# A change to a kernel

A Trainium2 kernel in Tile. Each change is traced through the code before it is run; then its result is given, and at the end why.

## The reference

~~~python
import jax, jax.numpy as jnp
from jax import lax
import numpy as np
D_MODEL = 1024
BATCH = 1
SEQ = 512
DEPTH = 2
DEC_BATCH = 8
DEC_SEQ = 4
PAST_LEN = 4096
PAGE_SIZE = 128
N_MIXERS = 2
N_CONV_LAYERS = (DEPTH + 1) // 2
N_RET_LAYERS = DEPTH // 2
CONV_WIDTH = 3
N_HEADS = 4
QK_DIM = D_MODEL
HEAD_DK = QK_DIM // N_HEADS
V_DIM = 2 * D_MODEL
HEAD_DV = V_DIM // N_HEADS
RET_IN = 2 * QK_DIM + 2 * V_DIM
CHUNK = 128
D_FF = -(-8 * D_MODEL // (3 * 256)) * 256
RMS_EPS = 1e-6
GN_EPS = 1e-6
ROPE_BASE = 10000.0
kernel_name = "hybrid_shortconv_retention_decode_step"
def rmsnorm(x, g):
    xf = x.astype(jnp.float32)
    y = xf * lax.rsqrt(jnp.mean(xf * xf, axis=-1, keepdims=True) + RMS_EPS)
    return (y * g.astype(jnp.float32)).astype(x.dtype)
def swiglu(x, w_gate, w_up, w_down):
    return (jax.nn.silu(x @ w_gate) * (x @ w_up)) @ w_down
def short_conv_mixer(x, buf, w_in, w_conv, w_out):
    L = x.shape[1]
    b, c, h = jnp.split(x @ w_in, 3, axis=-1)
    u = c * h
    full = jnp.concatenate([buf.astype(u.dtype), u], axis=1)
    y = sum(w_conv[j] * full[:, j:j + L] for j in range(CONV_WIDTH))
    out = (b * y) @ w_out
    return out, full[:, -(CONV_WIDTH - 1):]
def rotary(x, pos):
    half = x.shape[-1] // 2
    inv = ROPE_BASE ** (-jnp.arange(half, dtype=jnp.float32) / half)
    ang = pos.astype(jnp.float32)[:, None] * inv[None, :]
    cos, sin = jnp.cos(ang), jnp.sin(ang)
    xf = x.astype(jnp.float32)
    x1, x2 = xf[..., :half], xf[..., half:]
    return jnp.concatenate([x1 * cos - x2 * sin, x1 * sin + x2 * cos], axis=-1).astype(x.dtype)
def retention_chunkwise(q, k, v, s0):
    B, H, L, _ = q.shape
    C = L if L <= CHUNK else CHUNK
    n = L // C
    dt = q.dtype
    log_g = jnp.log(1.0 - 2.0 ** (-5.0 - jnp.arange(H, dtype=jnp.float32)))
    idx = jnp.arange(C, dtype=jnp.float32)
    diff = idx[:, None] - idx[None, :]
    decay = jnp.where(diff[None] >= 0, jnp.exp(jnp.maximum(diff, 0.0)[None] * log_g[:, None, None]), 0.0).astype(dt)
    cross_w = jnp.exp((idx[None] + 1.0) * log_g[:, None]).astype(dt)
    state_w = jnp.exp((C - 1.0 - idx[None]) * log_g[:, None]).astype(dt)
    chunk_decay = jnp.exp(C * log_g).astype(dt)
    def to_chunks(t):
        return jnp.moveaxis(t.reshape(B, H, n, C, t.shape[-1]), 2, 0)
    def step(S, qkv):
        qc, kc, vc = qkv
        scores = jnp.einsum('bhid,bhjd->bhij', qc, kc) * decay
        inner = jnp.einsum('bhij,bhjv->bhiv', scores, vc)
        cross = jnp.einsum('bhid,bhdv->bhiv', qc, S) * cross_w[:, :, None]
        S_new = S * chunk_decay[:, None, None] + jnp.einsum('bhjd,bhjv->bhdv', kc * state_w[:, :, None], vc)
        return S_new, inner + cross
    S, o = lax.scan(step, s0.astype(dt), (to_chunks(q), to_chunks(k), to_chunks(v)))
    o = jnp.moveaxis(o, 0, 2).reshape(B, H, L, v.shape[-1])
    return o, S
def retention_mixer(x, s0, pos, w_in, gn_g, w_out):
    B, L, _ = x.shape
    z = x @ w_in
    q, k, v, g = jnp.split(z, [QK_DIM, 2 * QK_DIM, 2 * QK_DIM + V_DIM], axis=-1)
    q = q.reshape(B, L, N_HEADS, HEAD_DK).transpose(0, 2, 1, 3)
    k = k.reshape(B, L, N_HEADS, HEAD_DK).transpose(0, 2, 1, 3)
    v = v.reshape(B, L, N_HEADS, HEAD_DV).transpose(0, 2, 1, 3)
    q = rotary(q, pos)
    k = rotary(k, pos) * (HEAD_DK ** -0.5)
    o, S = retention_chunkwise(q, k, v, s0)
    of = o.astype(jnp.float32)
    mu = jnp.mean(of, axis=-1, keepdims=True)
    var = jnp.mean(jnp.square(of - mu), axis=-1, keepdims=True)
    of = (of - mu) * lax.rsqrt(var + GN_EPS)
    of = of.transpose(0, 2, 1, 3).reshape(B, L, V_DIM) * gn_g.astype(jnp.float32)
    out = (jax.nn.silu(g) * of.astype(x.dtype)) @ w_out
    return out, S
def trunk(x, conv_bufs, ret_states, pos, norm_mix, norm_ffn, conv_w_in, conv_w, conv_w_out,
          ret_w_in, ret_gn, ret_w_out, ffn_w_gate, ffn_w_up, ffn_w_down, final_norm):
    new_conv, new_ret = [], []
    for i in range(DEPTH):
        j = i // N_MIXERS
        h = rmsnorm(x, norm_mix[i])
        if i % N_MIXERS == 0:
            m, st = short_conv_mixer(h, conv_bufs[j], conv_w_in[j], conv_w[j], conv_w_out[j])
            new_conv.append(st)
        else:
            m, st = retention_mixer(h, ret_states[j], pos, ret_w_in[j], ret_gn[j], ret_w_out[j])
            new_ret.append(st)
        x = x + m
        x = x + swiglu(rmsnorm(x, norm_ffn[i]), ffn_w_gate[i], ffn_w_up[i], ffn_w_down[i])
    return rmsnorm(x, final_norm), jnp.stack(new_conv), jnp.stack(new_ret)
def setup_inputs(seed: int = 0) -> dict:
    key = jax.random.key(seed)
    ks = jax.random.split(key, 16)
    nrm = jax.random.normal
    D = D_MODEL
    return {
        "x_prompt": nrm(ks[0], (BATCH, SEQ, D), jnp.float32),
        "x_sample": nrm(ks[1], (DEC_BATCH, DEC_SEQ, D), jnp.float32),
        "state_conv": nrm(ks[2], (N_CONV_LAYERS, DEC_BATCH, CONV_WIDTH - 1, D), jnp.float32),
        "state_ret": 0.5 * nrm(ks[3], (N_RET_LAYERS, DEC_BATCH, N_HEADS, HEAD_DK, HEAD_DV), jnp.float32),
        "norm_mix": 1.0 + 0.02 * nrm(ks[4], (DEPTH, D), jnp.float32),
        "norm_ffn": 1.0 + 0.02 * nrm(ks[5], (DEPTH, D), jnp.float32),
        "conv_w_in": nrm(ks[6], (N_CONV_LAYERS, D, 3 * D), jnp.float32) * D ** -0.5,
        "conv_w": nrm(ks[7], (N_CONV_LAYERS, CONV_WIDTH, D), jnp.float32) * CONV_WIDTH ** -0.5,
        "conv_w_out": nrm(ks[8], (N_CONV_LAYERS, D, D), jnp.float32) * D ** -0.5,
        "ret_w_in": nrm(ks[9], (N_RET_LAYERS, D, RET_IN), jnp.float32) * D ** -0.5,
        "ret_gn": 1.0 + 0.02 * nrm(ks[10], (N_RET_LAYERS, V_DIM), jnp.float32),
        "ret_w_out": nrm(ks[11], (N_RET_LAYERS, V_DIM, D), jnp.float32) * V_DIM ** -0.5,
        "ffn_w_gate": nrm(ks[12], (DEPTH, D, D_FF), jnp.float32) * D ** -0.5,
        "ffn_w_up": nrm(ks[13], (DEPTH, D, D_FF), jnp.float32) * D ** -0.5,
        "ffn_w_down": nrm(ks[14], (DEPTH, D_FF, D), jnp.float32) * D_FF ** -0.5,
        "final_norm": 1.0 + 0.02 * nrm(ks[15], (D,), jnp.float32),
    }
def reference(x_prompt, x_sample, state_conv, state_ret, norm_mix, norm_ffn, conv_w_in, conv_w,
              conv_w_out, ret_w_in, ret_gn, ret_w_out, ffn_w_gate, ffn_w_up, ffn_w_down, final_norm):
    Bp, Lp, _ = x_prompt.shape
    Ls = x_sample.shape[1]
    conv0 = jnp.zeros((N_CONV_LAYERS, Bp, CONV_WIDTH - 1, D_MODEL), x_prompt.dtype)
    ret0 = jnp.zeros((N_RET_LAYERS, Bp, N_HEADS, HEAD_DK, HEAD_DV), x_prompt.dtype)
    pos_p = jnp.arange(Lp, dtype=jnp.float32)
    pos_s = PAST_LEN + jnp.arange(Ls, dtype=jnp.float32)
    w = (norm_mix, norm_ffn, conv_w_in, conv_w, conv_w_out, ret_w_in, ret_gn, ret_w_out,
         ffn_w_gate, ffn_w_up, ffn_w_down, final_norm)
    y_prompt, conv_prompt, ret_prompt = trunk(x_prompt, conv0, ret0, pos_p, *w)
    y_sample, conv_sample, ret_sample = trunk(x_sample, state_conv, state_ret, pos_s, *w)
    return (y_prompt, y_sample, conv_prompt, conv_sample, ret_prompt, ret_sample)
_drawn_inputs = setup_inputs
def setup_inputs(seed=0):
    import zlib
    import numpy as np
    out = dict(_drawn_inputs(seed))
    spreads = {}
    factors = {'norm_ffn': 3.157, 'ret_gn': 7.439, 'final_norm': 2.848}
    for name, (base, spread) in spreads.items():
        noise = np.random.default_rng([zlib.crc32(name.encode()), seed]).standard_normal(out[name].shape)
        drawn = base * np.exp(spread * noise) if base else spread * noise
        out[name] = __import__('jax').numpy.asarray(drawn.astype(out[name].dtype))
    for name, factor in factors.items():
        out[name] = (out[name] * factor).astype(out[name].dtype)
    return out
~~~

## The kernel

This version passes the check below. Parts that the changes do not touch are left out, as marked.

~~~python
from contextlib import ExitStack
import concourse.bass as bass
import concourse.tile as tile
from concourse import mybir
from concourse._compat import with_exitstack
F32 = mybir.dt.float32
F32R = mybir.dt.float32r
AF = mybir.ActivationFunctionType
ALU = mybir.AluOpType
P = 128
D = 1024
KT = D // P
SEQ = 512
NB = 8
DS = 4
NS = NB * DS
NSLOT = NB * (2 + DS)
T = SEQ + NS
TS = NSLOT + SEQ
HT = T // 2
NH = 4
DV = 512
# ... lines 23 to 25 left out
KP = KT // 2
GROUP = 3
PAST = 4096
EPS = 1e-6
# ... lines 30 to 35 left out
MADE = [0, 4, 2, 6, 3, 7, 1, 5]
# ... lines 37 to 41 left out
def hybrid_decode_kernel(ctx: ExitStack, tc: tile.TileContext, a: dict, o: dict):
    nc = tc.nc
    const = ctx.enter_context(tc.tile_pool(name="const", bufs=1))
    resid = ctx.enter_context(tc.tile_pool(name="resid", bufs=1))
    wts = ctx.enter_context(tc.tile_pool(name="wts", bufs=3))
    uid = [0]
    def nm(s):
        uid[0] += 1
        return f"{s}_{uid[0]}"
    ps = ctx.enter_context(tc.tile_pool(name="ps", bufs=2, space=bass.MemoryType.PSUM))
    kinds, at = ["m"], [0]
    def wide(kind):
        kinds[0], at[0] = kind, 0
    def psum():
        kind = kinds[0][at[0] % len(kinds[0])]
        at[0] += 1
# ... lines 58 to 62 left out
    def half(pt, hf):
        return pt[hf] if isinstance(pt, list) else pt[:, hf, :]
    def each(fn, pt, *aps):
        if isinstance(pt, list):
            for hf in range(2):
                fn(pt[hf][:, :HT], *[ap[:, hf, :] for ap in aps])
# ... lines 69 to 73 left out
    mask_s, ident, mean_w = rest[:, :NS], rest[:, NS : NS + P], rest[:, NS + P :]
    mask_r = cb[:, 1312:]
    columns = [(mask_p, slice(0, 512)), (where_p, slice(800, 1312)), (mask_r, slice(1312, NCONST)), (rest, slice(512, 800))]
# ... lines 77 to 82 left out
    def g_mix(layer, kt):
        return vec[:, layer * KT + kt : layer * KT + kt + 1]
    def g_ffn(layer, kt):
        return vec[:, 16 + layer * KT + kt : 16 + layer * KT + kt + 1]
# ... lines 87 to 92 left out
    x = [resid.tile([P, T], F32, tag=f"x{k}", name=f"x{k}") for k in range(KT)]
    parts = resid.tile([P, 2 * KT, T], F32R, tag="parts", name="parts")
    xh, xl = [[parts[:, i * KT + k, :] for k in range(KT)] for i in range(2)]
    blocks_of_parts = parts.rearrange("p a (b c) -> p (a b) c", b=2)
    sqacc = resid.tile([P, T], F32, tag="sqacc", name="sqacc")
    sqlast = resid.tile([P, T], F32, tag="sqlast", name="sqlast")
    R = resid.tile([P, 2, HT], F32, tag="R", name="R")
    rN = resid.tile([P, 6], F32, tag="rN", name="rN")
# ... lines 101 to 103 left out
    def parts2(n, pool=None, tags=("wh", "wl")):
        return [(pool or wts).tile([P, n], F32R, tag=t, name=nm(t)) for t in tags]
    def load_piece(src, n, parts=False, sw=None, keep=None, adding=False):
        if sw is None:
            w = wts.tile([P, n], F32, tag="w", name=nm("w"))
            wh, wl = parts2(n)
        else:
            w = sw.tile([P, n], F32, tag="w2", name=nm("w2"))
            wh, wl = parts2(n, sw, ("h2", "l2"))
        def load(c=slice(0, n), queue=nc.sync):
            last_load[0] = queue.dma_start(w[:, c], src[:, c])
        def parted(c=slice(0, n)):
            if adding:
                return (split_adding if adding is True else mixed)(wh, wl, w, src)
            return split(wh[:, c], wl[:, c], w[:, c])
        if keep is not None:
            keep.append(w)
        if parts:
            return wh, wl, load, parted
        load()
        parted()
        return wh, wl
    last_product = [None]
    def mm3(out, lh, ll, rh, rl, start, stop):
        nc.tensor.matmul(out, lh, rh, start=start, stop=False, skip_group_check=True)
        nc.tensor.matmul(out, lh, rl, start=False, stop=False, skip_group_check=True)
        last_product[0] = nc.tensor.matmul(out, ll, rh, start=False, stop=stop, skip_group_check=True)
    def project(pt, wh, wl, off, ah, al, first=True, last=True, ks=None, hfs=(0, 1), weave=iter(())):
        ks = list(ks or range(len(ah)))
        for k in ks:
            c = slice(off + k * P, off + (k + 1) * P)
            for i, (w, act) in enumerate(((wh, ah), (wh, al), (wl, ah))):
                for hf in hfs:
                    last_product[0] = nc.tensor.matmul(
                        half(pt, hf)[:, :HT],
                        w[:, c],
                        act[k][:, hf * HT : (hf + 1) * HT],
                        start=(first and k == ks[0] and i == 0),
                        stop=(last and k == ks[-1] and i == 2),
                    )
            next(weave, None)
    last_low, last_minus, last_mixed = [None], [None], [None]
    def halves(t):
        return t.rearrange("p (a b) -> p a b", a=2)
    def split(dh, dl, src):
        h = nc.scalar.activation(dh, src, AF.Copy)
        last_low[0] = nc.vector.tensor_sub(dl, src, dh.bitcast(F32))
        return h
    def split_adding(dh, dl, w, src=None):
        src = w if src is None else src
        nc.scalar.activation(dh, w, AF.Copy)
        last_minus[0] = nc.scalar.activation(dl, dh.bitcast(F32), AF.Copy, scale=-1.0)
        nc.gpsimd.dma_start(like(dl, src), src, accum_op=ALU.add)
    def like(t, src):
        return t.rearrange("p (s c) -> p s c", s=2) if len(src.shape) > len(t.shape) else t
    last_x = [None, None]
    def split_x(kt, gain, c=slice(0, T)):
        h = last_x[0] = nc.scalar.activation(xh[kt][:, c], x[kt][:, c], AF.Copy, scale=gain)
        last_x[1] = nc.vector.scalar_tensor_tensor(
            xl[kt][:, c], x[kt][:, c], gain, xh[kt][:, c].bitcast(F32), op0=ALU.mult, op1=ALU.subtract
# ... lines 164 to 175 stand in the diff
            (add or nc.gpsimd).tensor_tensor(sqacc[:, c], sqacc[:, c], sq[:, c], op=ALU.add)
    def rsqrt(out, var, n, eps=None):
        if eps is None:
            nc.vector.tensor_scalar_add(out, var, EPS)
        else:
            nc.vector.tensor_add(out, var, eps)
        nc.gpsimd.tensor_tensor(out, out, expo[: out.shape[0], :n], op=ALU.pow)
    def spread(out, tt, lo, hi):
        return nc.tensor.matmul(
            out, rN[:, tt : tt + 1].to_broadcast([P, P]), ident[:, lo:hi], start=True, stop=True, skip_group_check=True
        )
    def rms_scale(sample=False, pt=None, rest=4):
        n = 6 if sample else 5
        pt = pt or psum()
        ms = half(pt, 0)[:, 496:502]
        cols = [slice(tt * P, (tt + 1) * P) for tt in range(4)] + [slice(T - P, T), slice(SEQ, T)]
        for tt in range(n):
            lhs = sqacc[:, cols[tt]]
            if tt == 5:
                lhs = sqlast[:, :P]
                nc.vector.tensor_copy(
                    lhs.rearrange("p (g c) -> p g c", c=NS),
                    sqacc[:, SEQ:].unsqueeze(1).to_broadcast([P, P // NS, NS]),
                )
            nc.tensor.matmul(ms[:, tt : tt + 1], lhs, mean_w[:, 0:1], start=True, stop=True)
            if tt < n - 1:
                yield
        rsqrt(rN[:, :n], ms[:, :n], n)
        for _ in range(rest):
            yield
        for tt, hf, at, lo, hi in (
            (0, 0, 0, 0, P), (1, 0, P, 0, P), (2, 0, 2 * P, 0, HT - 2 * P),
            (2, 1, 0, HT - 2 * P, P), (3, 1, 3 * P - HT, 0, P), (4, 1, SEQ - HT, P - NS, P),
        ):
            spread(half(pt, hf)[:, at : at + hi - lo], tt, lo, hi)
        each(lambda p, r: nc.scalar.activation(r, p, AF.Copy), pt, R)
    def drain(steps):
        for _ in steps:
            pass
    last_residual = [None]
    def residual(kt, pt):
        def add(p, xk):
            last_residual[0] = nc.vector.tensor_add(xk, xk, p)
        each(add, pt, halves(x[kt]))
# ... lines 220 to 228 left out
    def mixed(wh, wl, w, src):
        n = w.shape[1] // 2
        nc.scalar.activation(wh, w, AF.Copy)
        last_mixed[0] = nc.vector.tensor_sub(wl[:, :n], w[:, :n], wh[:, :n].bitcast(F32))
        nc.scalar.activation(wl[:, n:], wh[:, n:].bitcast(F32), AF.Copy, scale=-1.0)
        nc.gpsimd.dma_start(wl[:, n:], src[:, 1, :] if len(src.shape) == 3 else src[:, n:], accum_op=ALU.add)
    def weights7(src1, src2, sw, n, adding=False, spare=None, first=1, fourth=False, whole=False):
        order = (first, 1 - first)
        two = {i: wts.tile([P, 2 * n], F32, tag="w", name=nm("w")) for i in order[: 1 if fourth else 2]}
        two.setdefault(order[1], free[:, : 2 * n])
# ... lines 239 to 241 left out
        for i in order:
# ... lines 243 to 250 left out
        behind, p1, p2 = last_minus[0], parts2(2 * n), parts2(2 * n, sw, ("h2", "l2"))
# ... lines 252 to 255 left out
        with tc.issue_after(behind.ins) if adding else ExitStack():
# ... lines 257 to 260 left out
        with tc.issue_after(behind.ins) if adding else ExitStack():
            split(*p4, w4)
        def part(p, at):
            return [t[:, at * n : (at + 1) * n] for t in p]
# ... lines 265 to 269 left out
    class Job:
        def __init__(self, srcs, operand, sw, take, third=None, ks=range(KP), **places):
            self.srcs, self.operand, self.sw, self.take = srcs, operand, sw, take
            self.third, self.places, self.ks = third or bank, places, list(ks)
        order = (6, 5, 2)
        weave = iter(())
        def prepare(self, adding=False):
            self.w = weights7(*self.srcs, self.sw, len(self.ks) * P, adding, **self.places)
        def product(self, out, which, first):
            wh, wl = self.w[which]
            for j, k in enumerate(self.ks):
                c = slice(j * P, (j + 1) * P)
                bh, bl = self.operand(k, which)
                for i, (w, b) in enumerate(((wh, bh), (wh, bl), (wl, bh))):
                    last = nc.tensor.matmul(
                        out, w[:, c], b,
                        start=(first and j == 0 and i == 0), stop=(j == len(self.ks) - 1 and i == 2),
                        skip_group_check=True,
                    )
                if which not in (5, 6, 2):
                    with tc.issue_after(last.ins):
                        next(self.weave, None)
        def begin(self):
            self.a = bank()[:, :HT]
            self.product(self.a, 1, True)
            self.take("u1", self.a)
        def middle(self):
            for which in self.order:
                if which == 6:
                    self.product(self.a, 6, False)
                    self.take("u2", self.a)
                elif which == 5:
                    self.c = self.third()[:, :HT]
                    self.product(self.c, 5, True)
                    self.take("p5", self.c)
                else:
                    self.b = bank()[:, :HT]
                    self.product(self.b, 2, True)
                    self.take("c11", self.b)
            self.product(self.a, 7, False)
            self.take("u3", self.a)
        def end(self):
            self.product(self.c, 3, False)
            self.take("c12", self.c)
            self.product(self.a, 4, False)
            self.take("c21", self.a)
    def run(jobs, order, after, steps):
        jobs[0].order = order
        jobs[0].begin()
        jobs[0].weave = jobs[1].weave = steps
        for i, job in enumerate(jobs):
            nxt = jobs[i + 1] if i + 1 < len(jobs) else None
            if nxt is not None:
                nxt.prepare()
            job.middle()
            if nxt is not None:
                nxt.begin()
            job.end()
            after(i)
    def summed(dst, finish):
        def take(what, src):
            d = dst()
            first = {"u1": d[:, 0, :HT], "u2": d[:, 0, HT:], "p5": d[:, 1, HT:]}
            more = {"c11": first["u1"], "c12": first["u2"], "u3": first["p5"]}
            if what in first:
                nc.scalar.activation(first[what], src, AF.Copy)
            elif what in more:
                nc.vector.tensor_add(more[what], more[what], src)
            finish(what, src)
        return take
    wide("mmss")
    with ExitStack() as c0:
        low = c0.enter_context(tc.tile_pool(name="cv0", bufs=1, reuse_waits="tile"))
        sw = c0.enter_context(tc.tile_pool(name="cvs", bufs=1, reuse_waits="tile"))
        tp = c0.enter_context(tc.tile_pool(name="cv", bufs=4, reuse_waits="tile"))
        one = c0.enter_context(tc.tile_pool(name="cv1", bufs=1, reuse_waits="tile"))
        high = c0.enter_context(tc.tile_pool(name="cv2", bufs=1, side="right", reuse_waits="tile"))
        R2 = halves(sqlast)
        st = mask_p[:, : KT * NB * 2].rearrange("p (k b s) -> p k b s", k=KT, b=NB)
        cs = mask_p[:, P : P + KT * 18].rearrange("p (k n) -> p k n", k=KT)
        sum_place = where_p
        u = one.tile([P, 2, 2 + TS], F32, tag="u", name="u")
# ... lines 352 to 358 stand in the diff
            pieces[1][2](parts[0], nc.scalar)
            queued = last_load[0]
            pieces[2][2](parts[0])
            with tc.issue_after(queued.ins):
                nc.scalar.activation(R[:, 0, 0:1], ones[:, 0:1], AF.Silu)
            wm = bank()
            for _ in range(WARM):
                nc.tensor.matmul(wm[:, :P], ones, ones, start=True, stop=True)
            steps = [lambda c=slice(hf * HT, (hf + 1) * HT): split_x(0, g_mix(0, 0), c) for hf in range(2)]
            steps[1:1] = [lambda: pieces[0][3](parts[0])]
            steps += [lambda p=p: p[3](parts[0]) for p in pieces[1:]]
# ... lines 370 to 379 stand in the diff
                    last = step()
            nc.sync.dma_start(rest, a["cb"][:, columns[3][1]])
            nc.sync.dma_start(st, a["st"])
            with tc.issue_after(last.ins):
                for kt in range(KT):
                    square_sum(kt, None, add=nc.vector)
            pts = [psum() for _ in range(3)]
            for kt in range(KT):
                for p, pt in zip(pieces, pts):
                    project(pt, p[0], p[1], 0, xh, xl, kt == 0, kt == KT - 1, ks=[kt])
            return pts
        def products(f, js, weave=iter(())):
            pts = []
            for j in js:
                wh, wl = load_piece(a["cvin"][3 * f + j], KT * P)
                pt = psum()
                project(pt, wh, wl, 0, xh, xl, weave=weave)
                pts.append(pt)
            return pts
        sums = {}
        def operand_sums(k):
            f = fs[k]
            for j in range(2):
                kt = k + j * KP
# ... lines 404 to 409 left out
            sums[k] = [one.tile([P, 4, HT], F32R, tag=f"{t}{k}", name=nm(t)) for t in ("oh", "ol")]
            split(*sums[k], f)
        def operand(k, which):
            if which in (1, 2, 3):
                kt, c = k + (KP if which > 1 else 0), slice(HT, T) if which == 3 else slice(0, HT)
                return xh[kt][:, c], xl[kt][:, c]
            return [t[:, {5: 0, 7: 1, 4: 2, 6: 3}[which], :] for t in sums[k]]
        def temp(tag, n=T):
            return tp.tile([P, 2 * TS], F32, tag="t", name=nm(tag))[:, : 2 * n].rearrange("p (a b) -> p a b", a=2)
# ... lines 419 to 424 left out
        def taps(f, scaled=True):
            y = temp("y", TS)
            for i in range(2):
                nc.scalar.activation(y[:, i, :], u[:, i, :TS], AF.Copy, scale=w_cv(0, f + i))
                for j in (1, 2):
                    nc.vector.scalar_tensor_tensor(
                        y[:, i, :], u[:, i, j : j + TS], w_cv(j, f + i), y[:, i, :], op0=ALU.mult, op1=ALU.add
# ... lines 432 to 436 left out
            if scaled:
                r = R.rearrange("p a b -> p (a b)").unsqueeze(1).to_broadcast([P, 2, T])
# ... lines 439 to 441 left out
        def mixed_in(b, y, f):
            nc.vector.tensor_mul(b[:, :, :SEQ], b[:, :, :SEQ], y[:, :, NSLOT:])
            nc.vector.tensor_mul(tokens(b), tokens(b), slots(y)[..., :DS])
            yhh = low.tile([P, 2, T], F32R, tag=f"y{f // 2}", name=nm("yh"))
# ... lines 446 to 448 left out
        yll = high.tile([P, KT, T], F32R, tag="yl", name="yl")
# ... lines 450 to 452 left out
        steps = rms_scale(rest=5)
        pts = [start()]
        for d, pt in zip((b, c), pts[0]):
            each(lambda p, di: nc.scalar.activation(di, p, AF.Copy), pt, halves(d[:, 0, :]))
        pts.append(products(1, range(3), steps))
# ... lines 458 to 462 left out
        for i in range(2):
            ph = pts[i][2]
            nc.vector.tensor_mul(u[:, i, NSLOT + 2 : NSLOT + 2 + HT], half(ph, 0)[:, :HT], c[:, i, :HT])
            nc.vector.tensor_mul(u[:, i, NSLOT + 2 + HT :], half(ph, 1)[:, : SEQ - HT], c[:, i, HT:SEQ])
            nc.vector.tensor_mul(
                slots(u)[:, i, :, 2:], half(ph, 1)[:, SEQ - HT : HT].rearrange("p (b s) -> p b s", s=DS),
# ... lines 469 to 474 left out
        def job(f, j):
            def take(what, src):
# ... lines 477 to 479 left out
                if j == 1:
                    r = sqlast.unsqueeze(1).to_broadcast([P, 2, T])
# ... lines 482 to 501 left out
        jobs = [job(f, j) for f in range(2, KT, 2) for j in (1, 2, 0) if f > 2 or j != 1]
        wide("m")
        jobs[0].prepare()
        with ExitStack() as order:
            for last in (last_x[0], last_x[1], last_square[0]):
                order.enter_context(tc.issue_after(last.ins))
            for k in range(KP):
                operand_sums(k)
        mixed_in(b, taps(0, False), 0)
        run(jobs, (2, 5, 6), lambda i: None, iter(()))
# ... lines 512 to 514 left out
        for n in PAIRED[0][:2]:
            early.append((*load_piece(a["cvout"][n], KT * P), psum()))
            project(early[-1][2], *early[-1][:2], 0, yh, yl, last=False, ks=range(KT - 2))
        for i, n in enumerate(PAIRED[0]):
            if i < 2:
                wh, wl, pt = early[i]
                project(pt, wh, wl, 0, yh, yl, first=False, ks=(KT - 2, KT - 1))
            else:
                wh, wl = load_piece(a["cvout"][n], KT * P)
                pt = psum()
                project(pt, wh, wl, 0, yh, yl)
            residual(n, pt)
    def ffn(layer, next_gain, then=None):
        with ExitStack() as c1:
            tp = c1.enter_context(tc.tile_pool(name=f"ff{layer}", bufs=4, reuse_waits="tile"))
            sw = c1.enter_context(tc.tile_pool(name=f"sw{layer}", bufs=1, reuse_waits="tile"))
            fp = c1.enter_context(tc.tile_pool(name=f"ffp{layer}", bufs=2, reuse_waits="tile"))
            one = c1.enter_context(tc.tile_pool(name=f"ffo{layer}", bufs=1, reuse_waits="tile"))
            lp = c1.enter_context(tc.tile_pool(name=f"ffl{layer}", bufs=1, reuse_waits="tile"))
            up_ = c1.enter_context(tc.tile_pool(name=f"ffs{layer}", bufs=1, reuse_waits="tile"))
            def operand_tiles(i, blocks):
                pool = lp if i == KP - 1 else one
                return [pool.tile([P, blocks, HT], F32R, tag=f"{t}{i}", name=nm(t)) for t in ("oh", "ol")]
            oh, ol = zip(*[operand_tiles(i, 7) for i in range(KP)])
            def hidden(m):
                if m == HJ - 1:
                    return [[t[0][:, 2 * i : 2 * i + 2, :].rearrange("p a b -> p (a b)") for i in range(2)] for t in (oh, ol)]
                s = m % KP
                return (xh[s], xh[s + KP]), (xl[s], xl[s + KP])
            turned = {}
            def seven(m):
                if m % GROUP < 2:
                    at = blocks_of_parts[:, 14 * (m % GROUP) : 14 * (m % GROUP) + 14, :]
                    return [(t[:, 0:1, :], t[:, 1:3, :], t[:, 3:7, :]) for t in (at[:, :7, :], at[:, 7:, :])]
                rest = [fp.tile([P, 5, HT], F32R, tag="f", name=nm("f")) for _ in range(2)]
                return [
                    (t[:, 4:5, :], blocks_of_parts[:, 28 + 2 * i : 30 + 2 * i, :], t[:, 0:4, :]) for i, t in enumerate(rest)
                ]
            def tail(m, g, u):
                if m >= last[0]:
# ... lines 555 to 567 left out
                nc.gpsimd.dma_start(lt, t, accum_op=ALU.add)
# ... lines 569 to 574 left out
            def group_jobs(ms):
                c = slice(ms[0] * P, (ms[-1] + 1) * P)
                src = a["ffdn"][layer].rearrange("(s n) p c -> n p s c", s=2)
                def job(n):
                    where = {"c11": (0, 0), "c12": (0, 1), "c21": (1, 0), "p5": (1, 1), "u3": (1, 1)}
                    def take(what, p):
                        if what in ("u1", "u2"):
                            nc.scalar.activation(halves(sqlast)[:, int(what[1]) - 1, :], p, AF.Copy)
                            return
                        i, hf = where[what]
                        at = halves(x[n + i])[:, hf, :]
                        nc.vector.tensor_add(at, at, p)
                        if what == "c11":
                            nc.vector.tensor_add(x[n], x[n], sqlast)
                    return Job(
                        [src[n + i][:, :, c] for i in range(2)], lambda k, which: [t[which] for t in turned[k]], sw, take,
                        lambda: psum()[:, 0, :], ks=ms,
# ... lines 592 to 594 left out
            def operand(kt):
                k = kt % KP
                if kt < KP:
                    blocks[k] = fp.tile([P, 5, HT], F32, tag="f", name=nm("f"))
                f = blocks[k]
                where = f[:, 0:5:4, :] if kt < KP else f[:, 2:4, :]
                nc.scalar.activation(where, halves(x[kt]), AF.Copy, scale=g_ffn(layer, kt))
                return (operands_left if kt < KP else operands_rest)(f, oh[k], ol[k])
            def gate_up(m):
                made = {}
                def tile2(tag):
                    if tag not in made:
                        made[tag] = tp.tile([P, 2, T], F32, tag="gu", name=nm(tag))
                    return made[tag]
                def gate(what, src):
                    g = tile2("g")
                    r = R.rearrange("p a b -> p (a b)").unsqueeze(1).to_broadcast([P, 2, T])
# ... lines 612 to 628 left out
                return [
                    Job(
                        [a["ffgu"][layer, 2 * j + q] for j in (m, m + HJ)],
                        lambda k, which: [t[k][:, OPERAND[which], :] for t in (oh, ol)], sw,
                        summed(lambda tag="gu"[q]: tile2(tag), (gate, up)[q]),
# ... lines 634 to 637 left out
            def group_acts(ms):
                hl = [hidden(m) for m in ms]
                return [h[i] for i in range(2) for h, _ in hl], [l[i] for i in range(2) for _, l in hl]
            def group_weights(n, ms):
                c = slice(ms[0] * P, (ms[-1] + 1) * P)
                w = wts.tile([P, 2, len(ms) * P], F32, tag="w", name=nm("w"))
                for i in range(2):
                    last_load[0] = nc.sync.dma_start(w[:, i, :], a["ffdn"][layer, i * KT + n][:, c])
                wh, wl = parts2(2 * len(ms) * P)
                split(wh, wl, w.rearrange("p a b -> p (a b)"))
                return wh, wl
            def down(ms, order):
                ah, al = group_acts(ms)
                held = {m % KP for m in ms if m < HJ - 1}
# ... lines 652 to 654 left out
                for n in order[:LEAD]:
                    ahead[n] = group_weights(n, ms), psum()
                    project(ahead[n][1], *ahead[n][0], 0, ah, al, last=False, ks=older)
                for n in order:
                    if n in ahead:
                        (wh, wl), pt = ahead[n]
                        project(pt, wh, wl, 0, ah, al, first=False, ks=(g - 1, 2 * g - 1))
                    else:
                        wh, wl = group_weights(n, ms)
                        pt = psum()
                        project(pt, wh, wl, 0, ah, al)
                    residual(n, pt)
                    if next_gain is not None and n % KP not in held:
                        split_x(n, next_gain(n))
                    square_sum(n, tp, "gu", 4, first=order[0], last=made_in[-1])
                if next_gain is not None:
                    for n in order:
                        if n % KP in held:
                            split_x(n, next_gain(n))
            groups = [list(range(m, min(m + GROUP, HJ))) for m in range(0, HJ, GROUP)]
            last = groups[-1]
            jobs, behind = [], {}
            for m in range(HJ):
                jobs += gate_up(m)
                if m and m % GROUP == 0:
                    jobs += group_jobs(groups[m // GROUP - 1])
                    behind[len(jobs) - 1] = m
            for one_job in jobs[1::2]:
                one_job.places["fourth"] = True
            jobs[0].prepare(layer == 1)
            made_in = MADE if layer == 0 else list(range(KT))
            wide("m")
            made = None
            for kt in PAIRED[layer]:
                made = operand(kt)
                with ExitStack() as held:
                    if kt == KT - 1:
                        held.enter_context(tc.issue_after(made.ins))
                        held.enter_context(tc.issue_after(last_low[0].ins))
                    square_sum(kt, None, add=nc.vector)
            def after(i):
                if i in behind:
                    later[behind[i]]()
            steps = rms_scale(rest=9)
            run(jobs, (5, 6, 2), after, steps)
            drain(steps)
            late = LATE if layer == 1 else 0
            wide("mms" if late else "smm")
            down(last, made_in[: KT - late])
            if layer == 1:
                final(last, group_acts(last), group_weights, fp, tp)
            if then is not None:
                then(tp, fp, sw, operand_tiles, up_)
    def final(ms, acts, group_weights, fp, tp):
        ah, al = acts
        ws = [group_weights(n, ms) for n in range(KT - LATE, KT)]
        sums = {}
        def products(hf):
            c = slice(hf * HT, (hf + 1) * HT)
            for n in range(KT - LATE, KT):
# ... lines 715 to 723 stand in the diff
            y = [fp.tile([P, 4, HT], F32, tag="f", name=nm("ya")), tp.tile([P, 4, HT], F32, tag="gu", name=nm("yb"))]
            for kt in range(KT):
                with tc.issue_after(last_square[0].ins) if hf and kt == KT - 2 else ExitStack():
                    nc.scalar.activation(y[kt // 4][:, kt % 4, :], x[kt][:, c], AF.Copy, scale=g_fin(kt))
            return y
# ... lines 729 to 738 stand in the diff
                last_spread[0] = spread(pt[:, i * P : i * P + hi - lo], i, lo, hi)
            sums[hf] = pt[:, :HT]
        def out(hf, y, w):
            yy = y[w // 2][:, w % 2 * 2 : w % 2 * 2 + 2, :]
            if w == 0:
                with tc.issue_after(last_square[0].ins):
                    nc.scalar.activation(R[:, hf, :], sums[hf], AF.Copy)
# ... lines 746 to 755 stand in the diff
                for _ in range(n):
# ... lines 757 to 777 stand in the diff
    dram = ctx.enter_context(tc.tile_pool(name="dram", bufs=1, space=bass.MemoryType.DRAM))
    qk_made = [dram.tile([P, 2, T], F32, tag=f"qk{w}", name=nm("qkm")) for w in range(2)]
    k_made = {h: dram.tile([P, 2, T], F32, tag=f"k{h}", name=nm("km")) for h in range(1, NH)}
    gate_made = {h: dram.tile([P, 4, T], F32, tag=f"g{h}", name=nm("gm")) for h in range(NH)}
    def ahead(tp, fp, sw, operand_tiles, wp):
        wide("m")
        steps = rms_scale(True, [bank(), bank()])
        ws = [load_piece(a["rtqk"][0, 2 + dt], KT * P) for dt in range(2)]
        pts = [psum() for _ in ws]
        for part in (MADE[:KP], MADE[KP:]):
            for (wh, wl), pt in zip(ws, pts):
                first = part[0] == MADE[0]
                project(pt, wh, wl, 0, xh, xl, first, not first, ks=part, weave=iter(()) if first else steps)
        qs = []
        for dt in range(2):
            qw = load_piece(a["rtqk"][0, dt], KT * P, adding="half")
            qs.append(psum() if dt else [bank(), bank()])
            project(qs[dt], *qw, 0, xh, xl, weave=steps)
        drain(steps)
        made = [tp.tile([P, 2, T], F32, tag="gu", name=nm("qk")) for _ in range(2)]
        for which, two in ((1, pts), (0, qs)):
            for dt, pt in enumerate(two):
                each(lambda p, d: nc.scalar.activation(d, p, AF.Copy), pt, halves(made[which][:, dt, :]))
            nc.scalar.dma_start(qk_made[which], made[which])
        ft = tp.tile([P, 3, P], F32, tag="gu", name=nm("ft"))
# ... lines 803 to 806 left out
        def factors():
# ... lines 808 to 812 left out
            nc.gpsimd.tensor_tensor(ri, rN[:, :4], expo[:, 6:7].to_broadcast([P, 4]), op=ALU.pow)
            scale, back = [r.unsqueeze(2).to_broadcast([P, 4, NH]) for r in (rN[:, :4], ri)]
            nc.vector.tensor_mul(fv[:, :4, :], tab, scale)
            nc.vector.tensor_scalar(
                fv[:, 4, :], pt[:, 4 * NH : 5 * NH], rN[:, 5:6], rN[:, 5:6], op0=ALU.mult, op1=ALU.mult
            )
            nc.vector.tensor_mul(fe, tab, back)
            nc.vector.scalar_tensor_tensor(fe, fe, 256.0 * EPS, fe, op0=ALU.mult, op1=ALU.mult)
            nc.vector.tensor_mul(fv[:, :4, :], fv[:, :4, :], scale)
        sums = {}
        for i, k in enumerate(MADE[::2]):
            f = fp.tile([P, 4, HT], F32, tag="f", name=nm("f"))
            with ExitStack() as order:
                for last in last_x:
                    order.enter_context(tc.issue_after(last.ins))
                for j in range(2):
                    kt = k + j * KP
# ... lines 830 to 835 left out
            sums[k] = operand_tiles((i + 1) % KP, 4)
            split(*sums[k], f)
        def operand(k, which):
            if which in (1, 2, 3):
                kt, c = k + (KP if which > 1 else 0), slice(HT, T) if which == 3 else slice(0, HT)
                return xh[kt][:, c], xl[kt][:, c]
            return [t[:, {5: 0, 7: 1, 4: 2, 6: 3}[which], :] for t in sums[k]]
# ... lines 843 to 845 left out
        def spare():
            turn[0] += 1
            pool, tag = ((sw, "w4"), (wp, "snap"))[turn[0] % 2]
            return lambda: pool.tile([P, KP * P], F32, tag=tag, name=nm("w4"))
        def gates(h, n):
            made = {}
            def tile2():
                if not made:
                    made[0] = tp.tile([P, 2, T], F32, tag="gu", name=nm("gate"))
                return made[0]
            def gate(what, src):
                g = tile2()
                if what == "c21":
                    nc.scalar.activation(g[:, 1, :HT], src, AF.Copy)
                    r = R.rearrange("p a b -> p (a b)").unsqueeze(1).to_broadcast([P, 2, T])
# ... lines 861 to 870 left out
            if n is None:
                return Job([a["rtqk"][h, 2 + i] for i in range(2)], operand, sw, summed(tile2, k), third, spare=spare(), first=0)
            return Job([a["rtg"][h, n + i] for i in range(2)], operand, sw, summed(tile2, gate), third, spare=spare(), first=0)
        jobs = [gates(*hn) for hn in ((0, 0), (0, 2), (1, None), (1, 0), (1, 2), (2, None), (2, 0), (2, 2), (3, None), (3, 0), (3, 2))]
        for one_job in jobs[1::2]:
            one_job.places["fourth"] = True
        for one_job in jobs[-2:]:
            one_job.places["whole"] = True
        jobs[0].prepare()
        run(jobs, (2, 5, 6), lambda i: factors() if i == 1 else None, iter(()))
    ffn(0, lambda kt: g_mix(1, kt), ahead)
    with ExitStack() as c2:
# ... lines 883 to 886 left out
        tp = c2.enter_context(tc.tile_pool(name="rt", bufs=2, reuse_waits="tile"))
        one = c2.enter_context(tc.tile_pool(name="rt1", bufs=1, reuse_waits="tile"))
# ... lines 889 to 902 left out
        for kt in range(KT):
# ... lines 904 to 909 left out
        cos, sin = sqacc, sqlast
        for i, t in enumerate((cos, sin)):
            nc.sync.dma_start(t, a["rope"][i])
        def token_tiles(tt):
            return slice(tt * P, (tt + 1) * P)
        def qk_places(h):
            return {"rot": [
                pool.tile([P, 2, T], F32, tag=f"rot{w}", name=nm("rot"), bufs=1) for w, pool in enumerate((tp, kp))
            ]}
        def qk_loaded(st):
            for t, src in ((st["rot"][1], qk_made[1]), (st["rot"][0], qk_made[0])):
                with tc.issue_after((second_load if src is qk_made[1] else last_load)[0].ins):
# ... lines 922 to 924 left out
            with tc.issue_after(last_mixed[0].ins):
                for hf in range(2):
                    c = slice(hf * HT, (hf + 1) * HT)
# ... lines 928 to 931 left out
        def qk_project(h, st, which, dt, inside=None):
            wh, wl = load_piece(a["rtqk"][h, which * 2 + dt], KT * P)
            pt = [bank(), bank()] if inside else psum()
            if inside:
                project(pt, wh, wl, 0, xh, xl, last=False, ks=range(KP))
                inside()
                project(pt, wh, wl, 0, xh, xl, first=False, ks=range(KP, KT))
            else:
                project(pt, wh, wl, 0, xh, xl)
# ... lines 941 to 947 left out
        def products():
            return [pool.tile([P, T], F32, tag=f"rt{i}", name=nm("rt"), bufs=1) for i, pool in enumerate((kp, tp))]
        def rotate(r, t0, t1, c=slice(0, T)):
# ... lines 951 to 964 left out
        def swapped(second, shape, dtype, name):
            return (tp if second else vp).tile(shape, dtype, tag="gate" if second else "vyl", name=nm(name), bufs=1)
# ... lines 967 to 969 left out
        def value(h, st):
            pv = [bank() for _ in range(4)]
            pvs = psum()
            raw = []
            for c in range(4):
                wh, wl = load_piece(a["rtv"][h, c], 2 * DV, keep=raw)
                last_value[0] = last_load[0]
                for k2 in range(2):
                    kt = 2 * c + k2
                    cw = slice(k2 * DV, (k2 + 1) * DV)
                    for tt in range(4):
                        ts_, out = token_tiles(tt), pv[tt]
                        nc.tensor.matmul(out, xh[kt][:, ts_], wh[:, cw], start=(kt == 0), stop=False)
                        nc.tensor.matmul(out, xh[kt][:, ts_], wl[:, cw], start=False, stop=False)
                        last = nc.tensor.matmul(out, xl[kt][:, ts_], wh[:, cw], start=False, stop=(kt == KT - 1))
# ... lines 985 to 1047 left out
        def state(h, st, c):
            knh, knl, k2 = st["kn"]
            vh, vl, v2 = st["v"]
            if c == 0:
                st["state"] = [bank(), bank()]
                st["mid"] = [
                    tp.tile([P, 2, DV], F32R, tag=t, name=nm("mid"), bufs=1) for t in ("rot0", "mid")
                ]
            for dt, pt in enumerate(st["state"]):
                for jt in (2 * c, 2 * c + 1):
                    at = slice((jt % 2) * 256 + dt * P, (jt % 2) * 256 + (dt + 1) * P)
# ... lines 1059 to 1113 left out
        def inner(h, st, it):
            vh, vl, _ = st["v"]
# ... lines 1116 to 1122 left out
            for jt in range(2 * c, it + 1):
                at = token_tiles((it % 2) if jt % 2 == 0 else 2)
# ... lines 1125 to 1218 left out
        def held_project(h, n, add=True, single=False):
# ... lines 1220 to 1243 left out
        for h in range(NH):
# ... lines 1245 to 1279 left out
            if more:
                nxt = qk_places(h + 1)
# ... lines 1282 to 1333 left out
def _tables(np):
    half = P
# ... lines 1336 to 1339 left out
    tp, ts = np.arange(SEQ), np.tile(np.arange(DS), NB)
# ... lines 1341 to 1355 left out
    for w, at in enumerate(((0, 2), (1,), (0, 1), (2,))):
# ... lines 1357 to 1360 left out
def kernel(**inputs):
# ... lines 1362 to 1375 left out
    gu = np.stack(
# ... lines 1377 to 1404 left out
    ins = {
# ... lines 1406 to 1437 left out
~~~

## The check

Each version is built for the chip and then run in the instruction-level simulator with its race detector on. The run must end, and the outputs must be finite and agree with the reference within bounds. A version can fail by a data race, a semaphore race, a deadlock, NaN or inf, wrong values, a read of memory that it has not written, or a refusal by the build. The simulator fills memory that was never written with NaN and refuses most reads of bytes that still belong to an earlier tile. Tile gives a tile its slot at its first write; tiles of one tag take their slots in the order in which the code first writes them, while other ready work may be reordered; a deadlock over slots is found when the kernel is built.

## Change 1, to the kernel above

~~~diff
--- before.py
+++ after.py
@@ -164,12 +164,13 @@
         )
         return h
     last_square = [None]
-    def square_sum(kt, pool, tag="sq", bufs=2, c=slice(0, T), first=0, last=KT - 1, add=None):
+    def square_sum(kt, pool, tag="sq", bufs=2, c=slice(0, T), first=0, last=KT - 1, add=None, apart=False):
         if kt == first:
             nc.scalar.activation(sqacc[:, c], x[kt][:, c], AF.Square)
         elif kt == last:
             last_square[0] = nc.scalar.activation(sqlast[:, c], x[kt][:, c], AF.Square)
-            nc.vector.tensor_add(sqacc[:, c], sqacc[:, c], sqlast[:, c])
+            if not apart:
+                nc.vector.tensor_add(sqacc[:, c], sqacc[:, c], sqlast[:, c])
         else:
             sq = pool.tile([P, T], F32, tag=tag, name=nm("sq"), bufs=bufs) if pool else sqlast
             nc.scalar.activation(sq[:, c], x[kt][:, c], AF.Square)
@@ -352,7 +353,7 @@
         fs = [low.tile([P, 4, HT], F32, tag=f"y{i}", name=nm("f")) for i in range(KP)]
         def start():
             pieces = [load_piece(a["cvin"][j], KT * P, parts=True) for j in range(3)]
-            parts = [slice(0, P), slice(P, KP * P), slice(KP * P, KT * P)]
+            parts = [slice(0, P), slice(P, 2 * P), slice(2 * P, 4 * P), slice(4 * P, 6 * P), slice(6 * P, KT * P)]
             nc.sync.dma_start(x[0], a["xT"][0])
             nc.scalar.dma_start(vec, a["vec"])
             pieces[0][2](parts[0])
@@ -370,10 +371,10 @@
             for kt in range(1, KT):
                 steps.append(lambda kt=kt: split_x(kt, g_mix(0, kt)))
                 nc.sync.dma_start(x[kt], a["xT"][kt])
-                if kt in (1, 3):
+                if kt in (1, 2, 4, 6):
                     for p in pieces:
-                        p[2](parts[1 + kt // 3])
-                        steps.append(lambda p=p, kt=kt: p[3](parts[1 + kt // 3]))
+                        p[2](parts[1 + kt // 2])
+                        steps.append(lambda p=p, kt=kt: p[3](parts[1 + kt // 2]))
             last = steps[0]()
             for step in steps[1:]:
                 with tc.issue_after(last.ins):
@@ -715,9 +716,14 @@
                 wh, wl = ws[n - KT + LATE]
                 pt = [None, None]
                 pt[hf] = bank()
-                project(pt, wh, wl, 0, ah, al, hfs=(hf,))
-                nc.vector.tensor_add(x[n][:, c], x[n][:, c], half(pt, hf)[:, :HT])
-                square_sum(n, tp, "gu", 4, c=c, add=nc.vector)
+                if hf:
+                    project(pt, wh, wl, 0, ah, al, last=False, hfs=(hf,), ks=range(2))
+                    yield
+                    project(pt, wh, wl, 0, ah, al, first=False, hfs=(hf,), ks=range(2, len(ah)))
+                else:
+                    project(pt, wh, wl, 0, ah, al, hfs=(hf,))
+                last_add[0] = nc.vector.tensor_add(x[n][:, c], x[n][:, c], half(pt, hf)[:, :HT])
+                square_sum(n, tp, "gu", 4, c=c, add=nc.vector, apart=hf == 1)
                 yield
         def gained(hf):
             c = slice(hf * HT, (hf + 1) * HT)
@@ -729,10 +735,15 @@
         def scale(hf):
             pt = bank()
             mq = pt[:, 496:499]
-            for i, at in enumerate((0, P, HT - P)):
-                cols = slice(hf * HT + at, hf * HT + at + P)
-                last_sum[hf] = nc.tensor.matmul(mq[:, i : i + 1], sqacc[:, cols], mean_w[:, 0:1], start=True, stop=True)
-            nc.vector.tensor_scalar_add(rN[:, :3], mq, EPS)
+            for t in (sqacc, sqlast)[: hf + 1]:
+                for i, at in enumerate((0, P, HT - P)):
+                    cols = slice(hf * HT + at, hf * HT + at + P)
+                    last_sum[hf] = nc.tensor.matmul(
+                        mq[:, i : i + 1], t[:, cols], mean_w[:, 0:1],
+                        start=(t is sqacc and (i == 0 or not hf)), stop=(t is sqlast or not hf), skip_group_check=True,
+                    )
+            with tc.issue_after(last_out[0].ins) if hf else ExitStack():
+                last_eps[0] = nc.vector.tensor_scalar_add(rN[:, :3], mq, EPS)
             nc.gpsimd.tensor_tensor(rN[:, :3], rN[:, :3], expo[:, :3], op=ALU.pow)
             yield
             for i, (lo, hi) in enumerate(((0, P), (0, P), (3 * P - HT, P))):
@@ -746,10 +757,10 @@
                 for i in range(2):
                     nc.gpsimd.tensor_tensor(yy[:, i, :], yy[:, i, :], R[:, hf, :], op=ALU.mult)
             else:
-                nc.vector.tensor_mul(yy, yy, sums[hf].unsqueeze(1).to_broadcast([P, 2, HT]))
+                last_out[0] = nc.vector.tensor_mul(yy, yy, sums[hf].unsqueeze(1).to_broadcast([P, 2, HT]))
             q = nc.sync if w % 2 else nc.scalar
             q.dma_start(o["yT"][hf][:, 2 * w : 2 * w + 2], yy)
-        last_sum, last_spread = {}, [None]
+        last_sum, last_spread, last_eps, last_out, last_add = {}, [None], [None], [None], [None]
         def idle(n, ins):
             with tc.issue_after(ins):
                 wm = bank()
@@ -757,21 +768,25 @@
                     last_spread[0] = nc.tensor.matmul(wm[:, :P], ones, ones, start=True, stop=True)
         drain(products(0))
         first, second = scale(0), products(1)
-        next(second)
+        for _ in range(3):
+            next(second)
         next(first)
         y0 = gained(0)
-        drain(second)
+        for _ in range(2):
+            next(second)
         drain(first)
         out(0, y0, 0)
         out(0, y0, 1)
-        idle(4, last_spread[0].ins)
+        drain(second)
+        with tc.issue_after(last_add[0].ins):
+            out(0, y0, 2)
         rest = scale(1)
         with tc.issue_after(last_spread[0].ins):
             next(rest)
         idle(5, last_sum[1].ins)
         y1 = gained(1)
-        out(0, y0, 2)
-        out(0, y0, 3)
+        with tc.issue_after(last_eps[0].ins):
+            out(0, y0, 3)
         drain(rest)
         for w in range(4):
             out(1, y1, w)
~~~

### Trace

1. Hunks in order.
 (a) `square_sum` gains `apart`. With it, the last k-tile's square stays in `sqlast` and is not added to `sqacc`.
 (b) `start()`: the column list `parts` goes from three slices to five.
 (c) The load loop triggers at `kt in (1, 2, 4, 6)` with index `1 + kt // 2`. It touches the tiles w, wh and wl of three pieces.
 (d) `products(hf)` in `final`: for hf = 1 the projection is cut at ks 2 with an extra `yield`. `last_add` is recorded, and `apart` is passed for hf = 1.
 (e) `scale(hf)`: for hf = 1 it runs six matmuls into columns 496..498 of one bank, over `sqacc` and then `sqlast`. The eps add gets an order edge.
 (f) `out` records `last_out`, and three new list cells appear.
 (g) The driver: generator steps are re-timed, `idle(4, ...)` is removed, `out(0, y0, 2)` moves, and it and `out(0, y0, 3)` gain edges.

2. Hunk (b)/(c), coverage. The slices are 0:128, 128:256, 256:512, 512:768, 768:1024. Trips: kt=1 gives index 1, kt=2 index 2, kt=4 index 3, kt=6 index 4. Index 0 is loaded by the explicit calls such as `pieces[0][2](parts[0])` and split by `p[3](parts[0])`. Piece 0 gets its split from `steps[1:1]`, pieces 1 and 2 from `steps +=`. All 1024 columns are therefore loaded and split before `project(... ks=[kt])` reads `w[:, c]` with c = kt*128.
 Does the late-bound lambda pick the wrong slice? `lambda p=p, kt=kt:` binds both values. Each step returns an activation (`split` and `split_x` both return `h`), so `last.ins` exists. The final step is still `split_x(7)`. Closed.

3. Hunk (a), callers. `apart` defaults to False, so only `products(1)` changes. There n runs KT-LATE..7 and `last` is KT-1 = 7, so only n=7 skips the add. `sqacc[:, 272:544]` then lacks exactly the n=7 square, and `sqlast[:, 272:544]` holds it. `products(0)` writes `sqlast[:, 0:272]`, disjoint columns. Middle squares use `tp` tiles because `pool` is given, so nothing overwrites `sqlast` before `scale(1)` reads it. Closed.

4. Hunk (d), the split projection. D_FF is 2816, so the groups of three blocks end with [9, 10], and `group_acts` gives 4 operands. The first call has ks 0,1: start at k=0,i=0 and no stop. The second has ks 2,3: `first=False`, stop at k=3,i=2. The bank stays open across the yield.
 Can another start clear its bits? Between the halves comes at most the work on `scale(0)`'s own `bank()`, a separate tile. The Trainium skill's PSUM page confines a first_mm clear to the bank holding the output, so the partial sum survives.

5. Hunk (e), hf = 0: `(sqacc, sqlast)[:1]` gives three matmuls, each with start True and stop True, as before.
 hf = 1: the sequence is sqacc i=0 start True, i=1 and i=2 start False, then sqlast i=0,1,2 start False, stop True. Do columns 497 and 498 pick up stale data? M = 128 covers all four quadrants, and the first matmul clears the whole bank's bits. The PSUM page says a matmul without first_mm overwrites where the bit is clear and adds where it is set. So i=1 and i=2 overwrite, and the sqlast passes add. The result is sqacc + sqlast, the same mean.

6. Could a start=False column run before the starting one? All three sqacc matmuls write one bank of one PSUM tile, where Tile gives two TensorE instructions queue order, so they keep code order on one queue. The PSUM page states that matmuls start and complete in program order. Each sqlast matmul rewrites the column of a sqacc matmul, so it must follow it. Columns: 272+144+128 = 544 = T, in bounds. Both operands are F32 SBUF tiles. The later `spread` with start=True into the same bank needs `rN`, which comes after `mq` was read. Closed.

7. Hunk (g), generator counts. `products(1)` yields twice per n, so 2*LATE times. The driver calls next three times, then twice, then drains. Five nexts need LATE of at least 3; LATE = 2 would raise StopIteration at the fifth. The line setting LATE is left out.
 A bound follows: `ws` keeps LATE weight sets in `wts` with bufs=3, all read again by `products(1)` after every `products(0)` projection. LATE above 3 would therefore block the passing code. LATE = 3 fits both bounds, but the value itself is not printed. With it, the trips are: n=5 part, n=5 done, n=6 part; then n=6 done, n=7 part; drain finishes n=7.

8. The new edges. `last_out` is set by `out(0,y0,1)` and `out(0,y0,2)` before `next(rest)` evaluates `last_out[0].ins`; for hf = 0 the conditional takes `ExitStack()`. `last_add` is set in products before `out(0,y0,2)`, and `last_eps` by `scale(1)` before `out(0,y0,3)`. The DVE order is n=7 add, out 2, eps, out 3. Every edge points to an instruction already traced, so the edges close no cycle. The inner `with` closes before the generator yields, so the nesting with the outer `issue_after` is clean. The cells are assigned before `drain(products(0))` first executes a body.

9. Bank slots. `value` holds four `bank()` tiles at once, so taking four slots: products(0) takes b1..b3, then b4 (n=5), b5 (n=6), b6 (scale 0), b7 (n=7), b8 (scale 1), b9 (idle). b6 is held until out 3, which waits on eps from b8. b8 takes the slot of b4, released by the n=5 add. b9 can take b5's. Does anything waiting on b6's slot precede out 3? No tile up to b9 needs it. No deadlock.

10. SBUF slots and reuse. Tag "gu" has 4 buffers: yb of y0 is live, the squares of n=5 and n=6 are transient, and yb of y1 comes later; at most four are needed. Tag "f" has 2, for the two y tiles. `rN` is rewritten by eps of hf 1 after the spreads of hf 0 were traced in `drain(first)`, so the write-after-read is tracked.
 In `out(0,y0,0)`, `last_square` is now the hf 0 square, which only weakens an ordering hint; data dependencies still order `R[:, 0, :]`. With `idle(4)` gone, `last_spread` is the real last spread, which exists.

11. Weighing. No race, unwritten read or wrong sum follows from the printed lines. The riskiest new access is the start=False accumulation into columns 497 and 498, closed by `start=(t is sqacc and (i == 0 or not hf))`, whose first matmul clears the bank. The remaining doubt is LATE, which the generator count needs to be at least 3. The forecast is a pass.

Verdict before the run: it passes the check (chance of passing: 88 in 100).

### Result

The version passed the check. It also gave the right result on a Trainium2 chip.

## Why change 1 passed

A near version gave wrong values:

~~~text
output 0 (1, 512, 1024): relative error 1.271e+00 (under 2e-2 is asked for); farthest at (0, 496, 610): 40.814640045166016 for 12.16300106048584
output 1 (8, 4, 1024): relative error 1.289e+00 (under 2e-2 is asked for); farthest at (3, 3, 863): -32.81663131713867 for -10.643746376037598
output 2 (1, 1, 2, 1024): relative error 7.385e-07 (under 2e-2 is asked for); farthest at (0, 0, 0, 631): 2.978159189224243 for 2.978154182434082
output 3 (1, 8, 2, 1024): relative error 7.488e-07 (under 2e-2 is asked for); farthest at (0, 0, 0, 603): -3.710481643676758 for -3.7104742527008057
[cut]
~~~

From that version to this one (the hunks that bear on the fault; 9 others are left out):

~~~diff
--- before.py
+++ after.py
@@ -737,7 +741,8 @@
                     last_sum[hf] = nc.tensor.matmul(
                         mq[:, i : i + 1], t[:, cols], mean_w[:, 0:1],
-                        start=(t is sqacc), stop=(t is sqlast or not hf), skip_group_check=True,
+                        start=(t is sqacc and (i == 0 or not hf)), stop=(t is sqlast or not hf), skip_group_check=True,
                     )
-            last_eps[0] = nc.vector.tensor_scalar_add(rN[:, :3], mq, EPS)
+            with tc.issue_after(last_out[0].ins) if hf else ExitStack():
+                last_eps[0] = nc.vector.tensor_scalar_add(rN[:, :3], mq, EPS)
             nc.gpsimd.tensor_tensor(rN[:, :3], rN[:, :3], expo[:, :3], op=ALU.pow)
             yield
~~~

The easiest place to break is the second half's mean in `scale(1)`. Six matmuls share one PSUM bank, and the `sqlast` pass must add to what the `sqacc` pass left. The PSUM page of the Trainium skill decides it: a starting matmul clears the written-bits of its whole bank in the quadrants it writes, and a later matmul without start overwrites where a bit is clear. `start=(t is sqacc and (i == 0 or not hf))` starts only at i=0. So i=1 and i=2 overwrite and set their bits, and all three `sqlast` matmuls add.

The near version had `start=(t is sqacc)`. Its starts at i=1 and i=2 cleared the bits of columns 0 and 1, so `sqlast` replaced those sums with the square of k-tile 7 alone. Only column 2 kept both.

The message fits. Token 496 lies at offset 224 of the second half, and sample (3, 3), at column 527, at offset 255; both use i=1. A mean over 128 of 1024 features gives outputs about sqrt(8), 2.8 times too large; the printed pairs give about 3.4 and 3.1. Offsets 0 to 255 hold 240 of 512 prompt tokens and 16 of 32 sample tokens, which predicts errors near 1.25 and 1.29. In the kernel before the change each column had one starting matmul and nothing accumulated.

The trace in hindsight. The forecast was right. Step 5 decided it, naming the bank-wide clear and the single start at i=0, which is exactly where the near version differs. Step 7 rested on the unprinted value of LATE; the run settles that the five `next(second)` calls do not exhaust the generator, so LATE is at least 3. Step 9 assumed four `bank()` slots from `value`, since the body of `bank` is left out; the pass settles that no slot deadlock occurs. Step 4 took the last group as two blocks although the line for HJ is left out. Step 6 rested on the queue order that Tile gives two TensorE instructions on one bank of a tile; the pass agrees.

To carry over, for several PSUM columns of one bank that become multi-pass sums open at once: check that only the first matmul in that bank and its quadrants starts; a start per column wipes the bits of the columns before it, and their second pass, coming after it, replaces the first.
